# A change to a kernel

A Trainium2 kernel in Tile. Each change is traced through the code before it is run; then its result is given, and at the end why.

## The inputs

From the reference program:

~~~python
D_MODEL = 2048
BATCH = 1
SEQ = 256
DEPTH = 2
N_MIXERS = 2
EPS = 1e-6
DA_HEADS = 8
DA_HEAD_DIM = 128
DA_V_DIM = 2 * DA_HEAD_DIM
DA_QK_WIDTH = DA_HEADS * 2 * DA_HEAD_DIM
DA_V_WIDTH = DA_HEADS * DA_V_DIM
ROPE_THETA = 500000.0
ROPE_DIM = DA_HEAD_DIM // 4
Q_BLOCK = 128
SSM_D_INNER = 2 * D_MODEL
SSM_HEAD_DIM = 64
SSM_HEADS = SSM_D_INNER // SSM_HEAD_DIM
SSM_GROUPS = 8
SSM_HPG = SSM_HEADS // SSM_GROUPS
SSM_D_STATE = 128
SSM_CONV = 4
SSM_CHUNK = 128
SSM_CONV_DIM = SSM_D_INNER + 2 * SSM_GROUPS * SSM_D_STATE
SSM_IN_DIM = SSM_D_INNER + SSM_CONV_DIM + SSM_HEADS
D_FF = 4 * D_MODEL
N_ATTN_LAYERS = (DEPTH + 1) // 2
N_SSM_LAYERS = DEPTH // 2
kernel_name = "hybrid_diffattn_mamba2_sqrelu"
_drawn_inputs = setup_inputs
def setup_inputs(seed: int = 0) -> dict:
    key = jax.random.key(seed)
    ks = jax.random.split(key, 20)
    f32 = jnp.float32
    nrm = lambda k, shape, scale: jax.random.normal(k, shape, f32) * scale
    dt0 = jnp.exp(jax.random.uniform(ks[11], (N_SSM_LAYERS, SSM_HEADS), f32, math.log(1e-3), math.log(1e-1)))
    return {
        "x": nrm(ks[0], (BATCH, SEQ, D_MODEL), 1.0),
        "mixer_norm": 1.0 + nrm(ks[1], (DEPTH, D_MODEL), 0.02),
        "mlp_norm": 1.0 + nrm(ks[2], (DEPTH, D_MODEL), 0.02),
        "attn_w_qkv": nrm(ks[3], (N_ATTN_LAYERS, D_MODEL, 2 * DA_QK_WIDTH + DA_V_WIDTH), D_MODEL ** -0.5),
        "attn_q_norm": 1.0 + nrm(ks[4], (N_ATTN_LAYERS, DA_HEAD_DIM), 0.02),
        "attn_k_norm": 1.0 + nrm(ks[5], (N_ATTN_LAYERS, DA_HEAD_DIM), 0.02),
        "attn_lambda": nrm(ks[6], (N_ATTN_LAYERS, 4, DA_HEAD_DIM), 0.1),
        "attn_subln": 1.0 + nrm(ks[7], (N_ATTN_LAYERS, DA_V_DIM), 0.02),
        "attn_w_o": nrm(ks[8], (N_ATTN_LAYERS, DA_V_WIDTH, D_MODEL), DA_V_WIDTH ** -0.5),
        "ssm_w_in": nrm(ks[9], (N_SSM_LAYERS, D_MODEL, SSM_IN_DIM), D_MODEL ** -0.5),
        "ssm_conv_w": nrm(ks[10], (N_SSM_LAYERS, SSM_CONV, SSM_CONV_DIM), SSM_CONV ** -0.5),
        "ssm_conv_b": nrm(ks[12], (N_SSM_LAYERS, SSM_CONV_DIM), 0.02),
        "ssm_dt_bias": dt0 + jnp.log(-jnp.expm1(-dt0)),
        "ssm_a_log": jnp.log(jax.random.uniform(ks[13], (N_SSM_LAYERS, SSM_HEADS), f32, 1.0, 16.0)),
        "ssm_d": 1.0 + nrm(ks[14], (N_SSM_LAYERS, SSM_HEADS), 0.02),
        "ssm_norm": 1.0 + nrm(ks[15], (N_SSM_LAYERS, SSM_D_INNER), 0.02),
        "ssm_w_out": nrm(ks[16], (N_SSM_LAYERS, SSM_D_INNER, D_MODEL), SSM_D_INNER ** -0.5),
        "mlp_w1": nrm(ks[17], (DEPTH, D_MODEL, D_FF), D_MODEL ** -0.5),
        "mlp_w2": nrm(ks[18], (DEPTH, D_FF, D_MODEL), D_FF ** -0.5),
    }
def setup_inputs(seed=0):
    import zlib
    import numpy as np
    out = dict(_drawn_inputs(seed))
    spreads = {}
    factors = {'attn_q_norm': 3.415,
     'attn_k_norm': 3.028,
     'attn_subln': 3.479,
     'ssm_conv_b': 4.205,
     'ssm_d': 8.0,
     'ssm_norm': 5.602}
    for name, (base, spread) in spreads.items():
        noise = np.random.default_rng([zlib.crc32(name.encode()), seed]).standard_normal(out[name].shape)
        drawn = base * np.exp(spread * noise) if base else spread * noise
        out[name] = __import__('jax').numpy.asarray(drawn.astype(out[name].dtype))
    for name, factor in factors.items():
        out[name] = (out[name] * factor).astype(out[name].dtype)
    return out
~~~

## The kernel

This version passes the check below.

~~~python
import math
from collections import deque
from contextlib import ExitStack
import numpy as np
import concourse.bass as bass
import concourse.tile as tile
from concourse import mybir
from concourse.masks import make_identity
from concourse._compat import with_exitstack
F32 = mybir.dt.float32
F32R = mybir.dt.float32r
BF16 = mybir.dt.bfloat16
AF = mybir.ActivationFunctionType
ALU = mybir.AluOpType
AX = mybir.AxisListType
PSUM = bass.MemoryType.PSUM
P = 128
T = 256
D = 2048
KT = D // P
NH = 8
HD = 128
FF = 8192
EPS = 1e-6
LAM_INIT = 0.8 - 0.6 * math.exp(-0.3 * 0)
ROPE_DIM = 32
ROPE_THETA = 500000.0
NG = 8
HPG = 8
SP = 64
MASKED = -1.0e30
C_MIX0, C_MLP0, C_MIX1, C_MLP1 = 0, 16, 32, 48
C_QG, C_KG, C_LAM, C_SUB = 64, 65, 66, 70
C_CW = 72
C_CB = C_CW + 48 * 4
C_DTB = C_CB + 48
C_ALOG = C_DTB + 1
C_SN = C_ALOG + 1
C_DS = C_SN + 32
NPAR = C_DS + 32
def bc(ap, n):
    return ap.unsqueeze(1).broadcast_to([ap.shape[0], n, ap.shape[1]])
def bc_in(ap, n):
    return ap.unsqueeze(2).broadcast_to([ap.shape[0], ap.shape[1], n])
class Side:
    def __init__(self):
        self.queues = (deque(), deque())
    def add(self, gen, slow=False):
        self.queues[slow].append(gen)
    def tick(self):
        for q in self.queues:
            while q:
                try:
                    next(q[0])
                    break
                except StopIteration:
                    q.popleft()
    def drain(self):
        while any(self.queues):
            self.tick()
def wait(n):
    for _ in range(n):
        yield
@with_exitstack
def trunk_kernel(ctx: ExitStack, tc: tile.TileContext, x, par, rope, qkv, wo, w10, w20, win, wdt, wout, w11, w21, out):
    nc = tc.nc
    V, S, G, PE = nc.vector, nc.scalar, nc.gpsimd, nc.tensor
    const = ctx.enter_context(tc.tile_pool(name="const", bufs=1))
    actp = ctx.enter_context(tc.tile_pool(name="actp", bufs=1))
    wp = ctx.enter_context(tc.tile_pool(name="wp", bufs=1))
    ps_mm = ctx.enter_context(tc.tile_pool(name="ps_mm", bufs=3, space=PSUM))
    ps_ax = ctx.enter_context(tc.tile_pool(name="ps_ax", bufs=3, space=PSUM))
    ps_2b = ctx.enter_context(tc.tile_pool(name="ps_2b", bufs=1, space=PSUM))
    S.preload_act_table_set("natural_log_exp_and_others")
    pa = const.tile([P, NPAR], F32, name="pa")
    nc.scalar.dma_start(out=pa, in_=par)
    ident = const.tile([P, P], F32, name="ident")
    make_identity(nc, ident)
    ones_r = const.tile([P, P], F32R, name="ones_r")
    V.memset(ones_r.bitcast(F32), 1.0)
    ones = ones_r.bitcast(F32)
    tri = const.tile([P, P], F32, name="tri")
    G.affine_select(out=tri, in_=ones, pattern=[[1, P]], compare_op=ALU.is_ge, fill=0.0, base=0, channel_multiplier=-1)
    eps_c = const.tile([P, 1], F32, name="eps_c")
    V.memset(eps_c, EPS)
    def aux():
        return ps_ax.tile([P, 512], F32, tag="aux", bufs=2, name="aux")
    def aux1():
        return ps_ax.tile([P, 512], F32, tag="aux1", bufs=1, name="aux1")
    def split(src, t):
        S.copy(out=t[:, 0, :], in_=src)
        V.tensor_tensor(out=t[:, 1, :], in0=src, in1=t[:, 0, :].bitcast(F32), op=ALU.subtract)
    def sums(out, t):
        for i in range(2):
            PE.matmul(out, lhsT=ones_r, rhs=t[:, i, :], start=(i == 0), stop=(i == 1))
    side = Side()
    h = [const.tile([P, 2, T], F32, name=f"h{j}") for j in range(KT // 2)]
    sqacc = const.tile([P, 2, T], F32, name="sqacc")
    def sub_block(raw, acts, acc, start, stop):
        wh = wp.tile([P, 1024], F32R, tag="wh", bufs=5, name="wh")
        wl = wp.tile([P, 1024], F32R, tag="wl", bufs=4, name="wl")
        S.copy(out=wh, in_=raw)
        V.tensor_tensor(out=wl, in0=raw, in1=wh.bitcast(F32), op=ALU.subtract)
        for k, (hi, lo) in enumerate(acts):
            w = wh[:, k * P:(k + 1) * P]
            PE.matmul(acc, lhsT=w, rhs=hi, start=(start and k == 0), stop=False)
            PE.matmul(acc, lhsT=w, rhs=lo, start=False, stop=False)
            if k % 4 == 3:
                side.tick()
        for k, (hi, lo) in enumerate(acts):
            PE.matmul(acc, lhsT=wl[:, k * P:(k + 1) * P], rhs=hi, start=False, stop=(stop and k == 7))
        side.tick()
    def load(src):
        raws = []
        for s in range(2):
            raw = wp.tile([P, 1024], F32, tag="raw", bufs=5, name="raw")
            nc.sync.dma_start(out=raw, in_=src[:, s * 1024:(s + 1) * 1024])
            raws.append(raw)
        return raws
    def block(src, acts, acc):
        raw = load(src)
        for s in range(2):
            sub_block(raw[s], acts[8 * s:8 * s + 8], acc, s == 0, s == 1)
    def pair(src, b, acts):
        pp = ps_mm.tile([P, 2, T], F32, tag="mm", name="pp")
        for t in range(2):
            block(src[b + t], acts, pp[:, t, :])
        return pp
    def half_pair(src, acts):
        pp = ps_mm.tile([P, 2, T], F32, tag="mm", name="pp")
        raw = load(src)
        for t in range(2):
            sub_block(raw[t], acts, pp[:, t, :], True, True)
        return pp
    def act_pair():
        t = actp.tile([P, 2, 2, T], F32R, tag="act", bufs=16, name="act")
        return t, [(t[:, j, 0, :], t[:, j, 1, :]) for j in range(2)]
    def split_pair(src):
        t, parts = act_pair()
        S.copy(out=t[:, :, 0, :], in_=src)
        V.tensor_tensor(out=t[:, :, 1, :], in0=src, in1=t[:, :, 0, :].bitcast(F32), op=ALU.subtract)
        return parts
    def norm_input(j, gain):
        if j == 0:
            S.activation(sqacc, h[j], AF.Square)
        else:
            sq = const.tile([P, 2, T], F32, tag="nsq", bufs=1, name="nsq")
            S.activation(sq, h[j], AF.Square)
            G.tensor_tensor(out=sqacc, in0=sqacc, in1=sq, op=ALU.add)
        t, parts = act_pair()
        for i in range(2):
            g = pa[:, gain + 2 * j + i:gain + 2 * j + i + 1]
            S.activation(t[:, i, 0, :], h[j][:, i, :], AF.Identity, scale=g)
            V.scalar_tensor_tensor(out=t[:, i, 1, :], in0=h[j][:, i, :], scalar=g, in1=t[:, i, 0, :].bitcast(F32),
                                   op0=ALU.mult, op1=ALU.subtract)
        return parts
    def rsqrt(pool, t, n, tag, bufs=1):
        y = pool.tile([P, n], F32, tag=tag + "y", bufs=bufs, name="rs_y")
        c = pool.tile([P, n], F32, tag=tag + "c", bufs=bufs, name="rs_c")
        S.activation(y, t, AF.Ln)
        S.activation(y, y, AF.Exp, scale=-0.5)
        S.activation(c, y, AF.Square)
        V.scalar_tensor_tensor(out=c, in0=c, scalar=-0.5, in1=t, op0=ALU.mult, op1=ALU.mult)
        V.scalar_tensor_tensor(out=c, in0=c, scalar=1.5, in1=y, op0=ALU.add, op1=ALU.mult)
        return c
    mean = const.tile([P, T], F32, name="mean")
    rstd = const.tile([P, T], F32, name="rstd")
    def norm_stats():
        V.tensor_tensor(out=mean, in0=sqacc[:, 0, :], in1=sqacc[:, 1, :], op=ALU.add)
        parts = const.tile([P, 2, T], F32R, tag="nsq", bufs=1, name="nss")
        split(mean, parts)
        yield from wait(2)
        ss = aux()
        sums(ss[:, 0:T], parts)
        yield
        V.tensor_scalar(out=mean, in0=ss[:, 0:T], scalar1=1.0 / D, scalar2=EPS, op0=ALU.mult, op1=ALU.add)
        c = rsqrt(const, mean, T, "n")
        V.tensor_copy(out=rstd, in_=c)
        yield
    def residual(pp, j):
        V.tensor_tensor(out=h[j], in0=pp, in1=h[j], op=ALU.add)
    xs = []
    for j in range(KT // 2):
        nc.sync.dma_start(out=h[j], in_=x[j])
        xs += norm_input(j, C_MIX0)
    with tc.tile_pool(name="att", bufs=1) as ap:
        ident_b = ap.tile([P, P], BF16, name="ident_b")
        V.tensor_copy(out=ident_b, in_=ident)
        mask_f = ap.tile([P, P], F32, name="mask_f")
        V.memset(mask_f, 0.0)
        G.affine_select(out=mask_f, in_=mask_f, pattern=[[-1, P]], compare_op=ALU.is_ge, fill=MASKED, base=0, channel_multiplier=1)
        mask_b = ap.tile([P, P], BF16, name="mask_b")
        V.tensor_copy(out=mask_b, in_=mask_f)
        rp = ap.tile([ROPE_DIM, 2, T], F32, name="rp")
        nc.scalar.dma_start(out=rp, in_=rope)
        qg = ap.tile([P, 1], F32, name="qg")
        V.tensor_scalar_mul(qg, pa[:, C_QG:C_QG + 1], HD ** -0.5)
        kg = pa[:, C_KG:C_KG + 1]
        gsub = ap.tile([P, 2], F32, name="gsub")
        V.tensor_scalar_mul(gsub, pa[:, C_SUB:C_SUB + 2], 1.0 - LAM_INIT)
        epsm = ap.tile([P, T], F32, name="epsm")
        rtok = ap.tile([P, 2], F32, name="rtok")
        neglam = ap.tile([P, 1], F32, name="neglam")
        def setup():
            yield from norm_stats()
            V.tensor_scalar_mul(epsm, mean, EPS)
            yield
            rt = aux()
            for t in range(2):
                PE.matmul(rt[:, t:t + 1], lhsT=rstd[:, t * P:(t + 1) * P], rhs=ident[:, 0:1], start=True, stop=True)
            V.tensor_copy(out=rtok, in_=rt[:, 0:2])
            yield
            lp = ap.tile([P, 2], F32, name="lp")
            V.tensor_tensor(out=lp, in0=pa[:, C_LAM:C_LAM + 4:2], in1=pa[:, C_LAM + 1:C_LAM + 4:2], op=ALU.mult)
            ls = aux()
            PE.matmul(ls[:, 0:2], lhsT=ones, rhs=lp, start=True, stop=True)
            le = ap.tile([P, 2], F32, name="le")
            S.activation(le, ls[:, 0:2], AF.Exp)
            V.scalar_tensor_tensor(out=neglam, in0=le[:, 1:2], scalar=-LAM_INIT, in1=le[:, 0:1], op0=ALU.add, op1=ALU.subtract)
            yield
        def qk_norm(pp, g, dst):
            sq = ap.tile([P, 2 * T], F32, tag="qt", bufs=2, name="sq")
            S.activation(sq, pp.rearrange("p a b -> p (a b)"), AF.Square)
            yield
            parts = ap.tile([P, 2, 2 * T], F32R, tag="sqr", bufs=1, name="sqr")
            split(sq, parts)
            yield from wait(2)
            ss = aux1()
            sums(ss, parts)
            yield
            t = ap.tile([P, 2, T], F32, tag="qt", bufs=2, name="qt")
            V.scalar_tensor_tensor(out=t, in0=ss.rearrange("p (a b) -> p a b", a=2), scalar=1.0 / HD, in1=bc(epsm, 2),
                                   op0=ALU.mult, op1=ALU.add)
            y = rsqrt(ap, t.rearrange("p a b -> p (a b)"), 2 * T, "sq", 1)
            yield
            V.scalar_tensor_tensor(out=dst, in0=pp, scalar=g, in1=y.rearrange("p (a b) -> p a b", a=2),
                                   op0=ALU.mult, op1=ALU.mult)
            yield
        def qk_work(pk, qkn, st):
            yield from qk_norm(pk, kg, qkn[:, 2:4, :])
            sh = ap.tile([ROPE_DIM, 4, T], F32, tag="sh", bufs=1, name="sh")
            r = qkn[0:ROPE_DIM]
            V.stream_shuffle(sh, r, mask=[(i + 16) % 32 for i in range(32)])
            yield
            V.tensor_tensor(out=r, in0=r, in1=bc(rp[:, 0, :], 4), op=ALU.mult)
            yield
            V.tensor_tensor(out=sh, in0=sh, in1=bc(rp[:, 1, :], 4), op=ALU.mult)
            yield
            V.tensor_tensor(out=r, in0=r, in1=sh, op=ALU.add)
            yield
            st.append(True)
        def av_work(hd, pv, qkn, st, parts_out):
            vt = ap.tile([P, 2, T], F32, tag="vt", bufs=1, name="vt")
            S.copy(out=vt, in_=pv)
            yield from wait(2)
            pvt = aux().rearrange("p (a b c) -> p a b c", a=2, b=2)
            for tb in range(2):
                for dv in range(2):
                    PE.transpose(pvt[:, tb, dv, :], vt[:, dv, tb * P:(tb + 1) * P], ident)
            v = ap.tile([P, 2, T], F32, tag="v", bufs=2, name="v")
            for tb in range(2):
                S.activation(v[:, tb, :], pvt[:, tb].rearrange("p a b -> p (a b)"), AF.Identity, scale=rtok[:, tb:tb + 1])
            yield
            while not st:
                yield
            yield
            sc = ps_2b.tile([P, 2, 512], F32, tag="two", name="sc")
            for c in range(2):
                for o, qb, kb in ((0, 0, 0), (P, 1, 0), (2 * P, 1, 1)):
                    PE.matmul(sc[:, c, o:o + P], lhsT=qkn[:, c, qb * P:(qb + 1) * P], rhs=qkn[:, 2 + c, kb * P:(kb + 1) * P],
                              start=True, stop=(qb != kb))
                    if qb == kb:
                        PE.matmul(sc[:, c, o:o + P], lhsT=ident_b, rhs=mask_b, start=False, stop=True)
                yield
            nm = ap.tile([P, 2, 2], F32, tag="nm", bufs=2, name="nm")
            es = ap.tile([P, 2, 2], F32, tag="es", bufs=2, name="es")
            regs = (slice(0, P), slice(P, 3 * P))
            for qb in range(2):
                V.tensor_reduce(out=nm[:, qb, :], in_=sc[:, :, regs[qb]], axis=AX.X, op=ALU.max, negate=True)
            yield
            p = ap.tile([P, 2, 3 * P], F32, tag="p", bufs=1, name="p")
            for qb in range(2):
                for c in range(2):
                    S.activation(p[:, c, regs[qb]], sc[:, c, regs[qb]], AF.Exp, bias=nm[:, qb, c:c + 1],
                                 accum_out=es[:, qb, c:c + 1])
                yield
            V.reciprocal(out=es, in_=es)
            V.tensor_scalar_mul(es[:, :, 1:2], es[:, :, 1:2], neglam)
            a = ap.tile([P, 3 * P], F32, tag="a", bufs=1, name="a")
            for qb in range(2):
                V.tensor_scalar_mul(p[:, 1, regs[qb]], p[:, 1, regs[qb]], es[:, qb, 1:2])
                V.scalar_tensor_tensor(out=a[:, regs[qb]], in0=p[:, 0, regs[qb]], scalar=es[:, qb, 0:1], in1=p[:, 1, regs[qb]],
                                       op0=ALU.mult, op1=ALU.add)
            yield from wait(3)
            pat = aux()
            for i in range(3):
                PE.transpose(pat[:, i * P:(i + 1) * P], a[:, i * P:(i + 1) * P], ident)
            at = ap.tile([P, 3 * P], F32, tag="at", bufs=1, name="at")
            S.copy(out=at, in_=pat[:, 0:3 * P])
            yield from wait(2)
            po = aux().rearrange("p (a b) -> p a b", a=2)
            for dv in range(2):
                PE.matmul(po[:, dv, 0:P], lhsT=v[:, 0, dv * P:(dv + 1) * P], rhs=at[:, 0:P], start=True, stop=True)
                PE.matmul(po[:, dv, P:T], lhsT=v[:, 0, dv * P:(dv + 1) * P], rhs=at[:, P:2 * P], start=True, stop=False)
                PE.matmul(po[:, dv, P:T], lhsT=v[:, 1, dv * P:(dv + 1) * P], rhs=at[:, 2 * P:3 * P], start=False, stop=True)
                yield
            sq = ap.tile([P, 2, T], F32, tag="on", bufs=1, name="sqo")
            S.activation(sq, po, AF.Square)
            V.tensor_tensor(out=sq[:, 0, :], in0=sq[:, 0, :], in1=sq[:, 1, :], op=ALU.add)
            yield
            parts = ap.tile([P, 2, T], F32R, tag="sor", bufs=1, name="sor")
            split(sq[:, 0, :], parts)
            yield from wait(3)
            ss = aux()
            sums(ss[:, 0:T], parts)
            yield
            t = ap.tile([P, T], F32, tag="ot", bufs=1, name="ot")
            V.tensor_scalar(out=t, in0=ss[:, 0:T], scalar1=1.0 / T, scalar2=EPS, op0=ALU.mult, op1=ALU.add)
            y = rsqrt(ap, t, T, "so", 1)
            yield
            on = ap.tile([P, 2, T], F32, tag="on", bufs=1, name="on")
            for dv in range(2):
                V.scalar_tensor_tensor(out=on[:, dv, :], in0=po[:, dv, :], scalar=gsub[:, dv:dv + 1], in1=y, op0=ALU.mult, op1=ALU.mult)
            yield
            parts_out[hd] = split_pair(on)
        side.add(setup())
        heads = {}
        for hd in range(NH):
            pq = pair(qkv, 6 * hd, xs)
            qkn = ap.tile([P, 4, T], F32, tag="qkn", bufs=2, name="qkn")
            side.add(qk_norm(pq, qg, qkn[:, 0:2, :]))
            pk = pair(qkv, 6 * hd + 2, xs)
            st = []
            side.add(qk_work(pk, qkn, st))
            pv = pair(qkv, 6 * hd + 4, xs)
            side.add(av_work(hd, pv, qkn, st, heads), slow=True)
        for j in range(KT // 2):
            residual(half_pair(wo[j], sum((heads[i] for i in range(4)), [])), j)
        side.drain()
        xs = []
        for j in range(KT // 2):
            residual(half_pair(wo[8 + j], sum((heads[i] for i in range(4, 8)), [])), j)
            xs += norm_input(j, C_MLP0)
    def mlp(xs, w1, w2, pool, after):
        side.add(norm_stats())
        for q in range(4):
            hid = []
            for j in range(8):
                pp = pair(w1, 16 * q + 2 * j, xs)
                r = pool.tile([P, 2, T], F32, tag="relu", bufs=2, name="relu")
                V.scalar_tensor_tensor(out=r, in0=pp, scalar=0.0, in1=bc(rstd, 2), op0=ALU.max, op1=ALU.mult)
                S.activation(r, r, AF.Square)
                hid += split_pair(r)
            for j in range(8):
                pp = pair(w2, 16 * q + 2 * j, hid)
                residual(pp, j)
                if q == 3:
                    after(j)
    xs_next = []
    with tc.tile_pool(name="mlp0", bufs=1) as mp:
        mlp(xs, w10, w20, mp, lambda j: xs_next.extend(norm_input(j, C_MIX1)))
    xs = xs_next
    with tc.tile_pool(name="ssm", bufs=1) as sp:
        dram_a = tc.dram_tile([64, T], F32, name="dram_a")
        rstdh = sp.tile([P, T], F32, name="rstdh")
        cwb = sp.tile([P, 48 * 5], F32, name="cwb")
        V.tensor_scalar_mul(cwb, pa[:, C_CW:C_CW + 48 * 5], 0.5)
        sgn = sp.tile([P, 1], F32, name="sgn")
        V.memset(sgn[0:64], 1.0)
        S.activation(sgn[64:P], pa[64:P, C_ALOG:C_ALOG + 1], AF.Exp)
        V.tensor_scalar_mul(sgn[64:P], sgn[64:P], -1.0)
        dtok = sp.tile([P, 2, P], F32, name="dtok")
        nega = sp.tile([P, 2, 64], F32, name="nega")
        dtde = sp.tile([P, 64], F32, name="dtde")
        us = [sp.tile([P, 2, T + 3], F32, name=f"u{i}") for i in range(2)]
        for u in us:
            V.memset(u[:, :, 0:3], 0.0)
        def dt_work(pp):
            V.tensor_scalar_mul(rstdh, rstd, 0.5)
            tmp = sp.tile([P, 4, T], F32, tag="xdt", bufs=1, name="tmp")
            v, e, z, s = (tmp[:, i, :] for i in range(4))
            V.tensor_tensor(out=v, in0=pp[:, 0, :], in1=rstd, op=ALU.mult)
            V.tensor_scalar_add(v, v, pa[:, C_DTB:C_DTB + 1])
            V.scalar_tensor_tensor(out=e, in0=v, scalar=-1.0, in1=v, op0=ALU.mult, op1=ALU.min)
            S.activation(e, e, AF.Exp)
            yield
            V.tensor_scalar_add(z, e, 2.0)
            V.reciprocal(out=z, in_=z)
            V.tensor_tensor(out=z, in0=z, in1=e, op=ALU.mult)
            V.tensor_tensor(out=e, in0=z, in1=z, op=ALU.mult)
            yield
            V.tensor_scalar(out=s, in0=e, scalar1=2.0 / 17.0, scalar2=2.0 / 15.0, op0=ALU.mult, op1=ALU.add)
            V.tensor_tensor(out=s, in0=s, in1=e, op=ALU.mult)
            for k in (13, 11, 9, 7, 5, 3):
                V.scalar_tensor_tensor(out=s, in0=s, scalar=2.0 / k, in1=e, op0=ALU.add, op1=ALU.mult)
            V.scalar_tensor_tensor(out=s, in0=s, scalar=2.0, in1=z, op0=ALU.add, op1=ALU.mult)
            V.scalar_tensor_tensor(out=v, in0=v, scalar=0.0, in1=s, op0=ALU.max, op1=ALU.add)
            V.tensor_scalar_mul(v, v, sgn)
            yield
            yield from wait(6)
            pt = aux()
            for c in range(2):
                PE.transpose(pt[:, c * P:(c + 1) * P], v[:, c * P:(c + 1) * P], ident)
            V.tensor_copy(out=dtok, in_=pt[:, 0:T].rearrange("p (c f) -> p c f", c=2))
            yield from wait(2)
            pc = aux()
            for c in range(2):
                PE.matmul(pc[:, 64 * c:64 * c + 64], lhsT=tri, rhs=dtok[:, c, 64:P], start=True, stop=True)
            PE.matmul(pc[:, P:P + 64], lhsT=ones, rhs=dtok[:, 0, 64:P], start=True, stop=True)
            V.tensor_scalar_mul(nega, pc[:, 0:P].rearrange("p (c f) -> p c f", c=2), -1.0)
            V.tensor_tensor(out=dtde, in0=pc[:, P:P + 64], in1=nega[:, 0, :], op=ALU.add)
            S.activation(dtde, dtde, AF.Exp)
            V.tensor_tensor(out=dtde, in0=dtde, in1=dtok[:, 0, 0:64], op=ALU.mult)
            yield
            pr = aux()
            for c in range(2):
                PE.matmul(pr[0:64, c * P:(c + 1) * P], lhsT=dtok[:, c, 64:P], rhs=tri, start=True, stop=True)
            ar = z[0:64]
            V.tensor_copy(out=ar, in_=pr[0:64, 0:T])
            nc.scalar.dma_start(out=dram_a, in_=ar)
            yield
        def conv_work(u, t0, dst, st):
            y = sp.tile([P, 2, T], F32, tag="cy", bufs=2, name="cy")
            for i in range(2):
                w = 4 * (t0 + i)
                S.activation(y[:, i, :], u[:, i, 3:3 + T], AF.Identity, scale=cwb[:, w + 3:w + 4], bias=cwb[:, 192 + t0 + i:193 + t0 + i])
                for k in (2, 1, 0):
                    V.scalar_tensor_tensor(out=y[:, i, :], in0=u[:, i, k:k + T], scalar=cwb[:, w + k:w + k + 1], in1=y[:, i, :],
                                           op0=ALU.mult, op1=ALU.add)
                    yield
            S.activation(dst, y, AF.Tanh)
            V.scalar_tensor_tensor(out=dst, in0=dst, scalar=1.0, in1=y, op0=ALU.add, op1=ALU.mult)
            yield
            st["conv"] += 1
        def gate(pp):
            z = sp.tile([P, 2, T], F32, tag="cy", bufs=2, name="zz")
            g = sp.tile([P, 2, T], F32, tag="gz", bufs=2, name="gz")
            V.tensor_tensor(out=z, in0=pp, in1=bc(rstdh, 2), op=ALU.mult)
            S.activation(g, z, AF.Tanh)
            V.scalar_tensor_tensor(out=g, in0=g, scalar=1.0, in1=z, op0=ALU.add, op1=ALU.mult)
            return g
        def ssd_work(g, st, parts_out):
            def spread(half):
                h0 = HPG * g + 4 * half
                ab = sp.tile([P, 4, T], F32, tag="ab", bufs=2, name="ab")
                nc.scalar.dma_start(out=ab, in_=dram_a[h0:h0 + 4, :].partition_broadcast(P))
                return ab
            while st["conv"] < 3:
                yield
            abs_ = [spread(0)]
            yield
            bcm, xss = st["bc"], st["x"]
            bt, ct = bcm[:, 0, :], bcm[:, 1, :]
            pcb = aux()
            for c in range(2):
                cs = slice(c * P, (c + 1) * P)
                PE.matmul(pcb[:, cs], lhsT=bt[:, cs], rhs=ct[:, cs], start=True, stop=True)
            PE.transpose(pcb[:, 2 * P:3 * P], bt[:, 0:P], ident)
            cb = sp.tile([P, 3 * P], F32, tag="cb", bufs=1, name="cb")
            V.tensor_tensor(out=cb[:, 0:2 * P].rearrange("p (a b) -> p a b", a=2), in0=pcb[:, 0:2 * P].rearrange("p (a b) -> p a b", a=2),
                            in1=bc(tri, 2), op=ALU.mult)
            S.copy(out=cb[:, 2 * P:3 * P], in_=pcb[:, 2 * P:3 * P])
            yield
            xdt = sp.tile([P, 2, HPG, SP], F32, tag="xdt", bufs=1, name="xdt")
            xde = sp.tile([P, HPG, SP], F32, tag="xde", bufs=1, name="xde")
            hs = slice(HPG * g, HPG * g + HPG)
            for c in range(2):
                px = aux()
                for t in range(4):
                    PE.transpose(px[:, t * P:(t + 1) * P], xss[t // 2][:, t % 2, c * P:(c + 1) * P], ident)
                pxv = px.rearrange("p (h d) -> p h d", h=HPG)
                V.tensor_tensor(out=xdt[:, c], in0=pxv, in1=bc_in(dtok[:, c, hs], SP), op=ALU.mult)
                if c == 0:
                    V.tensor_tensor(out=xde, in0=pxv, in1=bc_in(dtde[:, hs], SP), op=ALU.mult)
                yield
            abs_.append(spread(1))
            yield from wait(2)
            pst = aux()
            PE.matmul(pst, lhsT=cb[:, 2 * P:3 * P], rhs=xde.rearrange("p h d -> p (h d)"), start=True, stop=True)
            stt = sp.tile([P, HPG, SP], F32, tag="stt", bufs=1, name="stt")
            S.copy(out=stt, in_=pst.rearrange("p (h d) -> p h d", h=HPG))
            yield
            ygs = []
            for half in range(2):
                h0 = HPG * g + 4 * half
                ab = abs_[half]
                ms = []
                for c in range(2):
                    m = sp.tile([P, 4, P], F32, tag="m", bufs=3, name="m")
                    for i in range(4):
                        V.tensor_scalar(out=m[:, i, :], in0=ab[:, i, c * P:(c + 1) * P], scalar1=nega[:, c, h0 + i:h0 + i + 1],
                                        scalar2=0.0, op0=ALU.add, op1=ALU.min)
                    S.activation(m, m, AF.Exp)
                    yield
                    V.tensor_tensor(out=m, in0=m, in1=bc(cb[:, c * P:(c + 1) * P], 4), op=ALU.mult)
                    ms.append(m)
                    yield
                ce = sp.tile([P, 4, P], F32, tag="ce", bufs=1, name="ce")
                S.activation(ce, ab[:, :, P:T], AF.Exp)
                V.tensor_tensor(out=ce, in0=ce, in1=bc(ct[:, P:T], 4), op=ALU.mult)
                yield from wait(2)
                py = aux1().rearrange("p (a b) -> p a b", a=2)
                for i in range(4):
                    hd = 4 * half + i
                    o = py[64 * (i % 2):64 * (i % 2) + 64, i // 2, :]
                    PE.matmul(o[:, 0:P], lhsT=xdt[:, 0, hd, :], rhs=ms[0][:, i, :], start=True, stop=True)
                    PE.matmul(o[:, P:T], lhsT=xdt[:, 1, hd, :], rhs=ms[1][:, i, :], start=True, stop=False)
                    PE.matmul(o[:, P:T], lhsT=stt[:, hd, :], rhs=ce[:, i, :], start=False, stop=True)
                    yield
                yg = sp.tile([P, 2, T], F32, tag="yg", bufs=2, name="yg")
                for i in range(2):
                    col = C_DS + 4 * g + 2 * half + i
                    V.scalar_tensor_tensor(out=yg[:, i, :], in0=xss[half][:, i, :], scalar=pa[:, col:col + 1], in1=py[:, i, :],
                                           op0=ALU.mult, op1=ALU.add)
                yield
                while len(st["z"]) <= half:
                    yield
                V.tensor_tensor(out=yg, in0=yg, in1=st["z"][half], op=ALU.mult)
                ygs.append(yg)
                yield
            sq = [sp.tile([P, 2, T], F32, tag="m", bufs=3, name="ysq") for _ in range(2)]
            for i in range(2):
                S.activation(sq[i], ygs[i], AF.Square)
            yield
            V.tensor_tensor(out=sq[0], in0=sq[0], in1=sq[1], op=ALU.add)
            V.tensor_tensor(out=sq[0][:, 0, :], in0=sq[0][:, 0, :], in1=sq[0][:, 1, :], op=ALU.add)
            yield
            parts = sp.tile([P, 2, T], F32R, tag="m", bufs=3, name="ysr")
            split(sq[0][:, 0, :], parts)
            yield from wait(3)
            ss = aux()
            sums(ss[:, 0:T], parts)
            yield
            t = sp.tile([P, T], F32, tag="yt", bufs=1, name="yt")
            V.tensor_scalar(out=t, in0=ss[:, 0:T], scalar1=1.0 / 512.0, scalar2=EPS, op0=ALU.mult, op1=ALU.add)
            yield
            y = rsqrt(sp, t, T, "y")
            yield
            parts = []
            for half in range(2):
                for i in range(2):
                    col = C_SN + 4 * g + 2 * half + i
                    V.scalar_tensor_tensor(out=ygs[half][:, i, :], in0=ygs[half][:, i, :], scalar=pa[:, col:col + 1], in1=y,
                                           op0=ALU.mult, op1=ALU.mult)
                yield
                parts += split_pair(ygs[half])
                yield
            parts_out[g] = parts
        ys = {}
        pp = ps_mm.tile([P, 2, T], F32, tag="mm", name="pp")
        side.add(norm_stats())
        block(wdt[0], xs, pp[:, 0, :])
        side.drain()
        side.add(dt_work(pp))
        xs_next = []
        def in_group(g):
            st = {"x": [], "z": [], "conv": 0}
            for i in range(5):
                pp = pair(win, 10 * g + 2 * i, xs)
                if i < 3:
                    u = us[(3 * g + i) % 2]
                    V.tensor_tensor(out=u[:, :, 3:3 + T], in0=pp, in1=bc(rstd, 2), op=ALU.mult)
                    if i == 0:
                        dst = sp.tile([P, 2, T], F32, tag="bc", bufs=2, name="bc")
                        st["bc"] = dst
                    else:
                        dst = sp.tile([P, 2, T], F32, tag="xss", bufs=4, name="xss")
                        st["x"].append(dst)
                    side.add(conv_work(u, 6 * g + 2 * i, dst, st))
                    if i == 2:
                        side.add(ssd_work(g, st, ys), slow=True)
                else:
                    st["z"].append(gate(pp))
        def out_part(q, last):
            acts = ys[2 * q] + ys[2 * q + 1]
            for j in range(KT // 2):
                residual(half_pair(wout[8 * q + j], acts), j)
                if last:
                    xs_next.extend(norm_input(j, C_MLP1))
        for g in (0, 1, 2):
            in_group(g)
        out_part(0, False)
        for g in (3, 4):
            in_group(g)
        out_part(1, False)
        for g in (5, 6, 7):
            in_group(g)
        out_part(2, False)
        side.drain()
        out_part(3, True)
    xs = xs_next
    with tc.tile_pool(name="mlp1", bufs=1) as mp:
        mlp(xs, w11, w21, mp, lambda j: nc.sync.dma_start(out=out[j], in_=h[j]))
def _blocks(w, order=None):
    k, n = w.shape[0] // P, w.shape[1] // P
    b = w.reshape(k, P, n, P).transpose(2, 1, 0, 3)
    if order is not None:
        b = b[order]
    return np.ascontiguousarray(b).reshape(-1, P, k * P)
def _halves(w):
    m = w.shape[0] // (8 * P)
    b = w.reshape(m, 8, P, 8, 2, P).transpose(0, 3, 2, 4, 1, 5)
    return np.ascontiguousarray(b).reshape(m * 8, P, 2048)
def _quarters(w):
    b = w.reshape(4, 16, P, 16, P).transpose(0, 3, 2, 1, 4)
    return np.ascontiguousarray(b).reshape(64, P, 2048)
def _cols(v):
    return v.reshape(-1, P).T
def kernel(**inputs):
    import concourse.bacc as _bacc
    from concourse.bass_utils import run_bass_kernel_spmd as _run
    a = {k: np.asarray(v) for k, v in inputs.items()}
    f32 = np.float32
    x = np.ascontiguousarray(a["x"].reshape(T, 8, 2, P).transpose(1, 3, 2, 0))
    order, conv = [], []
    for g in range(NG):
        order += [64 + g, 72 + g] + [32 + 4 * g + i for i in range(4)] + [4 * g + i for i in range(4)]
        conv += [32 + g, 40 + g] + [4 * g + i for i in range(4)]
    w_in = a["ssm_w_in"][0]
    win = _blocks(w_in[:, :10240], order)
    wdt = _blocks(np.concatenate([w_in[:, 10240:], w_in[:, 10240:]], axis=1))
    qorder = []
    for hd in range(NH):
        qorder += [2 * hd, 2 * hd + 1, 16 + 2 * hd, 17 + 2 * hd, 32 + 2 * hd, 33 + 2 * hd]
    qkv = _blocks(a["attn_w_qkv"][0], qorder)
    cw = a["ssm_conv_w"][0].reshape(4, 48, P)[:, conv].transpose(2, 1, 0).reshape(P, 192)
    cb = a["ssm_conv_b"][0].reshape(48, P)[conv].T
    twice = lambda v: np.concatenate([v, v]).reshape(P, 1)
    par = np.concatenate(
        [
            _cols(a["mixer_norm"][0]), _cols(a["mlp_norm"][0]), _cols(a["mixer_norm"][1]), _cols(a["mlp_norm"][1]),
            a["attn_q_norm"][0].reshape(P, 1), a["attn_k_norm"][0].reshape(P, 1), a["attn_lambda"][0].T,
            _cols(a["attn_subln"][0]), cw, cb, twice(a["ssm_dt_bias"][0]), twice(a["ssm_a_log"][0]),
            _cols(a["ssm_norm"][0]), _cols(np.repeat(a["ssm_d"][0], SP)),
        ],
        axis=1,
    )
    par = np.ascontiguousarray(par)
    assert par.shape == (P, NPAR)
    inv = np.power(f32(ROPE_THETA), -np.arange(0, ROPE_DIM, 2, dtype=f32) / f32(ROPE_DIM))
    ang = np.arange(T, dtype=f32)[:, None] * inv[None, :]
    cos, sin = np.cos(ang).T, np.sin(ang).T
    rope = np.ascontiguousarray(np.stack([np.concatenate([cos, cos]), np.concatenate([-sin, sin])], axis=1).astype(f32))
    args = {
        "x": x, "par": par, "rope": rope, "qkv": qkv, "wo": _halves(a["attn_w_o"][0]),
        "w10": _blocks(a["mlp_w1"][0]), "w20": _quarters(a["mlp_w2"][0]), "win": win, "wdt": wdt,
        "wout": _halves(a["ssm_w_out"][0]), "w11": _blocks(a["mlp_w1"][1]), "w21": _quarters(a["mlp_w2"][1]),
    }
    nc = _bacc.Bacc("TRN2", target_bir_lowering=False, num_devices=1)
    aps, arrays = {}, {}
    for name, v in args.items():
        arrays[f"in_{name}"] = v
        aps[name] = nc.dram_tensor(f"in_{name}", v.shape, mybir.dt.from_np(v.dtype), kind="ExternalInput").ap()
    aps["out"] = nc.dram_tensor("out_0", (8, P, 2, T), F32, kind="ExternalOutput").ap()
    with tile.TileContext(nc) as tc:
        trunk_kernel(tc, **aps)
    r = _run(nc, [arrays], core_ids=[0])
    got = r.results[0]["out_0"]
    return np.ascontiguousarray(got.transpose(3, 0, 2, 1)).reshape(1, T, D)
~~~

## The check

Each version is built for the chip and then run in the instruction-level simulator with its race detector on. The run must end, and the outputs must be finite and agree with the reference within bounds. A version can fail by a data race, a semaphore race, a deadlock, NaN or inf, wrong values, a read of memory that it has not written, or a refusal by the build. The simulator fills memory that was never written with NaN and refuses most reads of bytes that still belong to an earlier tile. Tile gives a tile its slot at its first write; tiles of one tag take their slots in the order in which the code first writes them, while other ready work may be reordered; a deadlock over slots is found when the kernel is built. The race detector takes semaphore waits and drains, with what follows from them, as order. Queue order serves between TensorE's matmuls and transposes, except in the row-tile case below; on another engine it does not order a compute instruction's write after an earlier compute instruction's read, whatever the distance. It also counts as data races, when nothing orders them, two engines on one PSUM bank and 32-partition quadrant, reads included; two matmuls from different row tiles of one tiling mode into one bank and quadrant; and two Pool instructions in which different Q7 cores both read or both write the same 16 partitions, the cores being counted from each operand's start partition. A wait on an engine's compute instruction covers its earlier compute instructions. Most reads of SBUF or PSUM bytes last written under another tensor's name are refused, padding included.

## Change 1, to the kernel above

~~~diff
--- before.py
+++ after.py
@@ -68,9 +68,8 @@
     const = ctx.enter_context(tc.tile_pool(name="const", bufs=1))
     actp = ctx.enter_context(tc.tile_pool(name="actp", bufs=1))
     wp = ctx.enter_context(tc.tile_pool(name="wp", bufs=1))
-    ps_mm = ctx.enter_context(tc.tile_pool(name="ps_mm", bufs=3, space=PSUM))
+    ps_mm = ctx.enter_context(tc.tile_pool(name="ps_mm", bufs=2, space=PSUM))
     ps_ax = ctx.enter_context(tc.tile_pool(name="ps_ax", bufs=3, space=PSUM))
-    ps_2b = ctx.enter_context(tc.tile_pool(name="ps_2b", bufs=1, space=PSUM))
     S.preload_act_table_set("natural_log_exp_and_others")
     pa = const.tile([P, NPAR], F32, name="pa")
     nc.scalar.dma_start(out=pa, in_=par)
@@ -84,7 +83,7 @@
     eps_c = const.tile([P, 1], F32, name="eps_c")
     V.memset(eps_c, EPS)
     def aux():
-        return ps_ax.tile([P, 512], F32, tag="aux", bufs=2, name="aux")
+        return ps_ax.tile([P, 512], F32, tag="aux", bufs=3, name="aux")
     def aux1():
         return ps_ax.tile([P, 512], F32, tag="aux1", bufs=1, name="aux1")
     def split(src, t):
@@ -101,14 +100,12 @@
         wl = wp.tile([P, 1024], F32R, tag="wl", bufs=4, name="wl")
         S.copy(out=wh, in_=raw)
         V.tensor_tensor(out=wl, in0=raw, in1=wh.bitcast(F32), op=ALU.subtract)
-        for k, (hi, lo) in enumerate(acts):
-            w = wh[:, k * P:(k + 1) * P]
-            PE.matmul(acc, lhsT=w, rhs=hi, start=(start and k == 0), stop=False)
-            PE.matmul(acc, lhsT=w, rhs=lo, start=False, stop=False)
+        for k, act in enumerate(acts):
+            PE.matmul(acc, lhsT=wh[:, k * P:(k + 1) * P], rhs=act, start=(start and k == 0), stop=False)
             if k % 4 == 3:
                 side.tick()
-        for k, (hi, lo) in enumerate(acts):
-            PE.matmul(acc, lhsT=wl[:, k * P:(k + 1) * P], rhs=hi, start=False, stop=(stop and k == 7))
+        for k, act in enumerate(acts):
+            PE.matmul(acc[:, 0, :], lhsT=wl[:, k * P:(k + 1) * P], rhs=act[:, 0, :], start=False, stop=(stop and k == 7))
         side.tick()
     def load(src):
         raws = []
@@ -122,19 +119,19 @@
         for s in range(2):
             sub_block(raw[s], acts[8 * s:8 * s + 8], acc, s == 0, s == 1)
     def pair(src, b, acts):
-        pp = ps_mm.tile([P, 2, T], F32, tag="mm", name="pp")
+        pp = ps_mm.tile([P, 2, 2, T], F32, tag="mm", name="pp")
         for t in range(2):
-            block(src[b + t], acts, pp[:, t, :])
+            block(src[b + t], acts, pp[:, t])
         return pp
     def half_pair(src, acts):
-        pp = ps_mm.tile([P, 2, T], F32, tag="mm", name="pp")
+        pp = ps_mm.tile([P, 2, 2, T], F32, tag="mm", name="pp")
         raw = load(src)
         for t in range(2):
-            sub_block(raw[t], acts, pp[:, t, :], True, True)
+            sub_block(raw[t], acts, pp[:, t], True, True)
         return pp
     def act_pair():
         t = actp.tile([P, 2, 2, T], F32R, tag="act", bufs=16, name="act")
-        return t, [(t[:, j, 0, :], t[:, j, 1, :]) for j in range(2)]
+        return t, [t[:, j] for j in range(2)]
     def split_pair(src):
         t, parts = act_pair()
         S.copy(out=t[:, :, 0, :], in_=src)
@@ -169,7 +166,7 @@
         V.tensor_tensor(out=mean, in0=sqacc[:, 0, :], in1=sqacc[:, 1, :], op=ALU.add)
         parts = const.tile([P, 2, T], F32R, tag="nsq", bufs=1, name="nss")
         split(mean, parts)
-        yield from wait(2)
+        yield from wait(4)
         ss = aux()
         sums(ss[:, 0:T], parts)
         yield
@@ -177,8 +174,12 @@
         c = rsqrt(const, mean, T, "n")
         V.tensor_copy(out=rstd, in_=c)
         yield
+    def total(out, pp):
+        S.copy(out=out, in_=pp[:, :, 1, :])
+        V.tensor_tensor(out=out, in0=pp[:, :, 0, :], in1=out, op=ALU.add)
     def residual(pp, j):
-        V.tensor_tensor(out=h[j], in0=pp, in1=h[j], op=ALU.add)
+        for i in range(2):
+            V.tensor_tensor(out=h[j], in0=pp[:, :, i, :], in1=h[j], op=ALU.add)
     xs = []
     for j in range(KT // 2):
         nc.sync.dma_start(out=h[j], in_=x[j])
@@ -219,8 +220,10 @@
             V.scalar_tensor_tensor(out=neglam, in0=le[:, 1:2], scalar=-LAM_INIT, in1=le[:, 0:1], op0=ALU.add, op1=ALU.subtract)
             yield
         def qk_norm(pp, g, dst):
+            total(dst, pp)
+            yield
             sq = ap.tile([P, 2 * T], F32, tag="qt", bufs=2, name="sq")
-            S.activation(sq, pp.rearrange("p a b -> p (a b)"), AF.Square)
+            S.activation(sq, dst.rearrange("p a b -> p (a b)"), AF.Square)
             yield
             parts = ap.tile([P, 2, 2 * T], F32R, tag="sqr", bufs=1, name="sqr")
             split(sq, parts)
@@ -233,7 +236,7 @@
                                    op0=ALU.mult, op1=ALU.add)
             y = rsqrt(ap, t.rearrange("p a b -> p (a b)"), 2 * T, "sq", 1)
             yield
-            V.scalar_tensor_tensor(out=dst, in0=pp, scalar=g, in1=y.rearrange("p (a b) -> p a b", a=2),
+            V.scalar_tensor_tensor(out=dst, in0=dst, scalar=g, in1=y.rearrange("p (a b) -> p a b", a=2),
                                    op0=ALU.mult, op1=ALU.mult)
             yield
         def qk_work(pk, qkn, st):
@@ -251,7 +254,7 @@
             st.append(True)
         def av_work(hd, pv, qkn, st, parts_out):
             vt = ap.tile([P, 2, T], F32, tag="vt", bufs=1, name="vt")
-            S.copy(out=vt, in_=pv)
+            total(vt, pv)
             yield from wait(2)
             pvt = aux().rearrange("p (a b c) -> p a b c", a=2, b=2)
             for tb in range(2):
@@ -263,25 +266,26 @@
             yield
             while not st:
                 yield
-            yield
-            sc = ps_2b.tile([P, 2, 512], F32, tag="two", name="sc")
-            for c in range(2):
-                for o, qb, kb in ((0, 0, 0), (P, 1, 0), (2 * P, 1, 1)):
-                    PE.matmul(sc[:, c, o:o + P], lhsT=qkn[:, c, qb * P:(qb + 1) * P], rhs=qkn[:, 2 + c, kb * P:(kb + 1) * P],
-                              start=True, stop=(qb != kb))
-                    if qb == kb:
-                        PE.matmul(sc[:, c, o:o + P], lhsT=ident_b, rhs=mask_b, start=False, stop=True)
-                yield
+            yield from wait(3)
             nm = ap.tile([P, 2, 2], F32, tag="nm", bufs=2, name="nm")
             es = ap.tile([P, 2, 2], F32, tag="es", bufs=2, name="es")
             regs = (slice(0, P), slice(P, 3 * P))
-            for qb in range(2):
-                V.tensor_reduce(out=nm[:, qb, :], in_=sc[:, :, regs[qb]], axis=AX.X, op=ALU.max, negate=True)
-            yield
+            scs = []
+            for c in range(2):
+                sc = aux()
+                for o, qb, kb in ((0, 0, 0), (P, 1, 0), (2 * P, 1, 1)):
+                    PE.matmul(sc[:, o:o + P], lhsT=qkn[:, c, qb * P:(qb + 1) * P], rhs=qkn[:, 2 + c, kb * P:(kb + 1) * P],
+                              start=True, stop=(qb != kb))
+                    if qb == kb:
+                        PE.matmul(sc[:, o:o + P], lhsT=ident_b, rhs=mask_b, start=False, stop=True)
+                for qb in range(2):
+                    V.tensor_reduce(out=nm[:, qb, c:c + 1], in_=sc[:, regs[qb]], axis=AX.X, op=ALU.max, negate=True)
+                scs.append(sc)
+                yield
             p = ap.tile([P, 2, 3 * P], F32, tag="p", bufs=1, name="p")
-            for qb in range(2):
-                for c in range(2):
-                    S.activation(p[:, c, regs[qb]], sc[:, c, regs[qb]], AF.Exp, bias=nm[:, qb, c:c + 1],
+            for c in range(2):
+                for qb in range(2):
+                    S.activation(p[:, c, regs[qb]], scs[c][:, regs[qb]], AF.Exp, bias=nm[:, qb, c:c + 1],
                                  accum_out=es[:, qb, c:c + 1])
                 yield
             V.reciprocal(out=es, in_=es)
@@ -348,7 +352,8 @@
             for j in range(8):
                 pp = pair(w1, 16 * q + 2 * j, xs)
                 r = pool.tile([P, 2, T], F32, tag="relu", bufs=2, name="relu")
-                V.scalar_tensor_tensor(out=r, in0=pp, scalar=0.0, in1=bc(rstd, 2), op0=ALU.max, op1=ALU.mult)
+                total(r, pp)
+                V.scalar_tensor_tensor(out=r, in0=r, scalar=0.0, in1=bc(rstd, 2), op0=ALU.max, op1=ALU.mult)
                 S.activation(r, r, AF.Square)
                 hid += split_pair(r)
             for j in range(8):
@@ -379,7 +384,9 @@
             V.tensor_scalar_mul(rstdh, rstd, 0.5)
             tmp = sp.tile([P, 4, T], F32, tag="xdt", bufs=1, name="tmp")
             v, e, z, s = (tmp[:, i, :] for i in range(4))
-            V.tensor_tensor(out=v, in0=pp[:, 0, :], in1=rstd, op=ALU.mult)
+            S.copy(out=v, in_=pp[:, 0, 1, :])
+            V.tensor_tensor(out=v, in0=pp[:, 0, 0, :], in1=v, op=ALU.add)
+            V.tensor_tensor(out=v, in0=v, in1=rstd, op=ALU.mult)
             V.tensor_scalar_add(v, v, pa[:, C_DTB:C_DTB + 1])
             V.scalar_tensor_tensor(out=e, in0=v, scalar=-1.0, in1=v, op0=ALU.mult, op1=ALU.min)
             S.activation(e, e, AF.Exp)
@@ -397,7 +404,7 @@
             V.scalar_tensor_tensor(out=v, in0=v, scalar=0.0, in1=s, op0=ALU.max, op1=ALU.add)
             V.tensor_scalar_mul(v, v, sgn)
             yield
-            yield from wait(6)
+            yield from wait(9)
             pt = aux()
             for c in range(2):
                 PE.transpose(pt[:, c * P:(c + 1) * P], v[:, c * P:(c + 1) * P], ident)
@@ -435,7 +442,8 @@
         def gate(pp):
             z = sp.tile([P, 2, T], F32, tag="cy", bufs=2, name="zz")
             g = sp.tile([P, 2, T], F32, tag="gz", bufs=2, name="gz")
-            V.tensor_tensor(out=z, in0=pp, in1=bc(rstdh, 2), op=ALU.mult)
+            total(z, pp)
+            V.tensor_tensor(out=z, in0=z, in1=bc(rstdh, 2), op=ALU.mult)
             S.activation(g, z, AF.Tanh)
             V.scalar_tensor_tensor(out=g, in0=g, scalar=1.0, in1=z, op0=ALU.add, op1=ALU.mult)
             return g
@@ -474,7 +482,7 @@
                     V.tensor_tensor(out=xde, in0=pxv, in1=bc_in(dtde[:, hs], SP), op=ALU.mult)
                 yield
             abs_.append(spread(1))
-            yield from wait(2)
+            yield from wait(4)
             pst = aux()
             PE.matmul(pst, lhsT=cb[:, 2 * P:3 * P], rhs=xde.rearrange("p h d -> p (h d)"), start=True, stop=True)
             stt = sp.tile([P, HPG, SP], F32, tag="stt", bufs=1, name="stt")
@@ -547,9 +555,9 @@
                 yield
             parts_out[g] = parts
         ys = {}
-        pp = ps_mm.tile([P, 2, T], F32, tag="mm", name="pp")
+        pp = ps_mm.tile([P, 2, 2, T], F32, tag="mm", name="pp")
         side.add(norm_stats())
-        block(wdt[0], xs, pp[:, 0, :])
+        block(wdt[0], xs, pp[:, 0])
         side.drain()
         side.add(dt_work(pp))
         xs_next = []
@@ -559,7 +567,9 @@
                 pp = pair(win, 10 * g + 2 * i, xs)
                 if i < 3:
                     u = us[(3 * g + i) % 2]
-                    V.tensor_tensor(out=u[:, :, 3:3 + T], in0=pp, in1=bc(rstd, 2), op=ALU.mult)
+                    ui = u[:, :, 3:3 + T]
+                    total(ui, pp)
+                    V.tensor_tensor(out=ui, in0=ui, in1=bc(rstd, 2), op=ALU.mult)
                     if i == 0:
                         dst = sp.tile([P, 2, T], F32, tag="bc", bufs=2, name="bc")
                         st["bc"] = dst
~~~

### Trace

1. The hunks in order.
 - Pools: `ps_mm` goes from 3 to 2 slots, `ps_2b` is removed, and `aux` goes from 2 to 3.
 - `sub_block`: one matmul takes `act` as `[P,2,T]`, and the low-weight matmul writes `acc[:, 0, :]`.
 - `pair`, `half_pair`: `pp` becomes `[P,2,2,T]`. `act_pair` returns `t[:, j]`.
 - `norm_stats` waits 4. `total` is new. `residual` adds twice.
 - `qk_norm` sums into `dst`. `av_work` sums into `vt` and holds the scores in two `aux` tiles.
 - `mlp`, `dt_work`, `gate` and `in_group` sum before scaling. Some waits grow. `wdt` uses `pp[:, 0]`.

2. PSUM space. A `pp` is 2·2·256·4 = 4096 bytes, two banks, so two slots take 4 banks. `aux` takes 3 and `aux1` takes 1. The total is 8 of 8 banks. Tag `two` was used only by the old `sc`, so no user of the removed pool remains.

3. Is the wide matmul legal? `acc` = `pp[:, t]` covers 512 fp32 columns, 2 KiB, exactly bank t of the tile. `rhs` is `t[:, j]`, 512 contiguous F32R values. The moving limit is 512, and the Trainium skill's PSUM page allows one bank per matmul output. `acc[:, 0, :]` and `act[:, 0, :]` are both 256 wide.

4. Accumulation bits. In `block`, s=0, k=0 has start true; it clears the bank's bits and overwrites all 512 columns. Trips k=1..7 add. The `wl` trips add to columns 0..255, whose bits are set. At s=1, start is false and everything adds. Block t=1 starts in another bank, so it cannot disturb t=0. Half 0 holds wh·hi + wl·hi and half 1 holds wh·lo, the same three products as before.
 No matmul that writes the low half has `stop=True`, since the matmul of the last stop writes only half 0. Does that leave it unreadable? The PSUM page says that last_mm has no observable effect and that a synchronised read of a partial sum is allowed. The data is complete and Tile orders the read.

5. `total`: ScalarE copies `pp[:, :, 1, :]`, then VectorE adds `pp[:, :, 0, :]` with `out`. That is one PSUM tensor input only. The pattern crosses two banks; the skill's advanced page says that one instruction may read several. Could ScalarE and VectorE meet in a bank? The VectorE instruction reads `out`, which the copy writes, so it waits. `residual` is two VectorE adds with one PSUM input each, and Tile orders the second behind the first through `h[j]`.

6. Are all consumers of acts changed? `heads`, `ys`, `xs` and `hid` feed only `sub_block`, which slices the new form. `norm_input` and `split_pair` still write both halves of `t` under its own name before any matmul.

7. Ticks. `sub_block` ticks 3 times, so a pair ticks 12 and a half pair 6. `setup` has 4+1+1+1+1+1 = 9 yields and ends on tick 10, inside the first `pq` pair, before `qk_norm` reads `epsm`. `qk_norm` now has 1+1+2+1+1+1 = 7 yields and fits in the `pk` pair. `qk_work` has 11 yields and appends to `st` on tick 12 of the `pv` pair. `av_work` has 2+1+3+2+2+3+2+2+1+3+1+1+1 = 24 yields and ends near tick 25 of the next head's 36. Each head's results are therefore traced before their use, and heads 0..3 exist at `wo`.

8. Could two `mm` slots deadlock? pq0 takes slot 0, pk0 slot 1, pv0 slot 0, pq1 slot 1. pv0 waits on `total(dst, pq0)`, traced at the first tick of the pk0 pair. pk1 waits on `total(vt, pv0)`, traced at the first tick of pq1; `vt` of the previous head was last read long before. The first write of `qkn` for head hd needs head hd-2 finished; that `av_work` ended in head hd-1. At the end, the second `wo` pair needs pv7, copied at tick 1. No release depends on a later `mm` tile.

9. `aux` lifetimes. sc0 and sc1 live together, the third slot stays free, and `pat` needs `a`, which follows the exps that release both. Later `po` stays live across `ss`, two tiles of three. `setup`'s tiles release on their own. No cycle.

10. Scores. For c=0, columns 0, 128 and 256 are written in order. The group at 0 is closed by its mask matmul before the start at 128 clears the bits, and the mask at 256 follows its own start. Reductions write `nm[:, qb, c:c+1]` for all four (qb,c) before the exps read them; `es` likewise gets all four. ScalarE exp on qb=0 against VectorE reduce on qb=1 share a bank, and Tile serialises same-bank pairs of two engines within one tensor.

11. In-place `dst` in `qk_norm`: squared, then scaled with g and y, with `pp` no longer needed. `pq` writes `qkn[:, 0:2]` and `pk` writes `qkn[:, 2:4]`; shuffle and rope follow. Values match.

12. MLP: `norm_stats` writes `rstd` on tick 6 of the first pair, and the first `rstd` read comes after 12. `relu` is max(sum,0)·rstd, taken after the complete sum, so nonlinearity is preserved.

13. SSM: `block(wdt[0])` fills `pp[:, 0]`, and `dt_work` reads only `pp[:, 0, 1, :]` and `pp[:, 0, 0, :]`; the unwritten half is never read. `dt_work` has 3+9+2+1+1 = 16 yields and ends at tick 17, so `dram_a` and `dtok` are traced before `ssd_work`, added after tick 36. conv0 runs in ticks 17 to 24 and reads u0 before u0 is rewritten after tick 36. `rstdh` is written at the first tick, before `gate`. Columns 0..2 of `u` remain zero, as `ui` begins at 3.

14. `ssd_work`: about 8 ticks of waiting plus 1+1+2+4+1+24+12 = 45. Added at tick 36 of a 60-tick group, it ends about tick 29 of the next, before the next gates at 48 and before `out_part` asks for `ys`. `gz`, `xss` and `bc` slots turn over in time; `act` counts are unchanged.

15. Weighing. No fault was found. The riskiest new access is the read of `pp[:, :, 1, :]`, whose group ends without a stop of its own while `mm` has only two slots. The `S.copy` in `total` is ordered after the matmuls and, for the attention tiles, traced at the first tick of the following pair. The forecast is a pass, with residual doubt on how the simulator views the missing stop.

Verdict before the run: it passes the check (chance of passing: 88 in 100).

### Result

The version passed the check.

## Why change 1 passed

A near version was refused by the build:

~~~text
AssertionError: tensor_tensor: in0 and in1 cannot both be in PSUM; an instruction reads at most one non-scalar input from PSUM (copy one to SBUF first)
  line 106, in sub_block: side.tick()
  line 54, in tick: next(q[0])
  line 222, in qk_norm: total(dst, pp)
  line 178, in total: V.tensor_tensor(out=out, in0=pp[:, :, 0, :], in1=pp[:, :, 1, :], op=ALU.add)
~~~

From that version to this one:

~~~diff
--- before.py
+++ after.py
@@ -176,5 +176,6 @@
         yield
     def total(out, pp):
-        V.tensor_tensor(out=out, in0=pp[:, :, 0, :], in1=pp[:, :, 1, :], op=ALU.add)
+        S.copy(out=out, in_=pp[:, :, 1, :])
+        V.tensor_tensor(out=out, in0=pp[:, :, 0, :], in1=out, op=ALU.add)
     def residual(pp, j):
         for i in range(2):
@@ -384,5 +385,6 @@
             tmp = sp.tile([P, 4, T], F32, tag="xdt", bufs=1, name="tmp")
             v, e, z, s = (tmp[:, i, :] for i in range(4))
-            V.tensor_tensor(out=v, in0=pp[:, 0, 0, :], in1=pp[:, 0, 1, :], op=ALU.add)
+            S.copy(out=v, in_=pp[:, 0, 1, :])
+            V.tensor_tensor(out=v, in0=pp[:, 0, 0, :], in1=v, op=ALU.add)
             V.tensor_tensor(out=v, in0=v, in1=rstd, op=ALU.mult)
             V.tensor_scalar_add(v, v, pa[:, C_DTB:C_DTB + 1])
~~~

The likeliest break was joining the two PSUM halves of `pp`. Columns 0 to 255 of each bank hold wh·hi + wl·hi and the other 256 hold wh·lo, so every consumer must add two PSUM regions. `total` does this with `S.copy(out=out, in_=pp[:, :, 1, :])`, then a VectorE add whose `in1=out` lies in SBUF. `dt_work` repeats the form with `v`.

The near version added `in0=pp[:, :, 0, :]` and `in1=pp[:, :, 1, :]` in one `tensor_tensor`. The build stopped there, reached through `qk_norm`: "in0 and in1 cannot both be in PSUM". Its same form in `dt_work` was not reached. The deciding rule is in the message. The Trainium skill's PSUM page states it too, and says that on the chip the second input reads as zeros without an error; built so, the wh·lo half would vanish (not run).

`residual` keeps the rule by adding each half to `h[j]` in turn. The rest holds by count: two `pp` slots of 4096 bytes take 4 banks, `aux` 3 and `aux1` 1, all 8. Each `mm` slot is released by a reader traced during the next pair, or directly after its matmuls.

The trace in hindsight. The forecast was right. Step 5 decided it: "one PSUM tensor input only" is the rule that the near version broke. Recounted, `qk_norm` has 7 yields, `av_work` 24 and `dt_work` 16. In step 14 the listed terms make 45 without the "about 8" ticks of waiting, and the end near tick 29 of the next group stands. The pass settles, for the checker, the doubt of step 15 about the missing stop on the low half, and the slot doubts of steps 8 and 9. It settles nothing about the chip; there the skill's PSUM page gives the missing stop no observable effect.

To carry over. When a change splits one PSUM accumulator into two partial sums, check at every consumer that no VectorE instruction takes both parts as tensor inputs, and that the part copied to SBUF is what the add reads.
